# A change to a kernel

A Trainium2 kernel in Tile. Each change is traced through the code before it is run; then its result is given, and at the end why.

## The inputs

From the reference program:

~~~python
D_MODEL = 1024
BATCH = 1
SEQ = 1024
DEPTH = 1
HGRN_EXPAND = 128
HGRN_HEADS = D_MODEL // HGRN_EXPAND
HGRN_DK = HGRN_EXPAND
HGRN_DV = D_MODEL // HGRN_HEADS
HGRN_K_WIDTH = HGRN_HEADS * HGRN_DK
HGRN_V_WIDTH = HGRN_HEADS * HGRN_DV
CHUNK = 64
CONV_CH = D_MODEL
CONV_K = 31
D_FF = 2816
FFN_RESIDUAL = 0.5
N_MOD = 9
EPS = 1e-6
IN_SIZES = (HGRN_K_WIDTH, HGRN_K_WIDTH, HGRN_V_WIDTH, HGRN_V_WIDTH, 2 * CONV_CH, D_MODEL, D_MODEL)
IN_WIDTH = sum(IN_SIZES)
IN_SPLITS = tuple(int(s) for s in np.cumsum(IN_SIZES)[:-1])
kernel_name = "hybrid_hgrn2_conformer_macaron_adaln"
_drawn_inputs = setup_inputs
def setup_inputs(seed: int = 0) -> dict:
    key = jax.random.key(seed)
    ks = jax.random.split(key, 24)
    D, L = D_MODEL, DEPTH
    nrm = lambda k, shape, fan_in: jax.random.normal(k, shape, jnp.float32) * (fan_in ** -0.5)
    gain = lambda k, shape: 1.0 + 0.02 * jax.random.normal(k, shape, jnp.float32)
    small = lambda k, shape: 0.02 * jax.random.normal(k, shape, jnp.float32)
    return {
        "x": jax.random.normal(ks[0], (BATCH, SEQ, D), jnp.float32),
        "c": jax.random.normal(ks[1], (BATCH, D), jnp.float32),
        "ada_w": nrm(ks[2], (L, D, N_MOD * D), D),
        "ada_b": small(ks[3], (L, N_MOD * D)),
        "norm_ffn1": gain(ks[4], (L, D)),
        "ffn1_w_in": nrm(ks[5], (L, D, 2 * D_FF), D),
        "ffn1_w_out": nrm(ks[6], (L, D_FF, D), D_FF),
        "norm_mix": gain(ks[7], (L, D)),
        "mix_w_in": nrm(ks[8], (L, D, IN_WIDTH), D),
        "hgrn_lb": 0.1 * jax.random.normal(ks[9], (L + 1, HGRN_K_WIDTH), jnp.float32),
        "hgrn_g": gain(ks[10], (L, HGRN_V_WIDTH)),
        "hgrn_w_o": nrm(ks[11], (L, HGRN_V_WIDTH, D), HGRN_V_WIDTH),
        "conv_w": nrm(ks[12], (L, CONV_K, CONV_CH), CONV_K),
        "conv_b": small(ks[13], (L, CONV_CH)),
        "conv_ln_g": gain(ks[14], (L, CONV_CH)),
        "conv_ln_b": small(ks[15], (L, CONV_CH)),
        "conv_w_o": nrm(ks[16], (L, CONV_CH, D), CONV_CH),
        "mix_w_out": nrm(ks[17], (L, D, D), D),
        "norm_ffn2": gain(ks[18], (L, D)),
        "ffn2_w_in": nrm(ks[19], (L, D, 2 * D_FF), D),
        "ffn2_w_out": nrm(ks[20], (L, D_FF, D), D_FF),
        "norm_final": gain(ks[21], (D,)),
    }
def setup_inputs(seed=0):
    import zlib
    import numpy as np
    out = dict(_drawn_inputs(seed))
    spreads = {}
    factors = {'norm_ffn1': 6.824,
     'norm_mix': 7.402,
     'hgrn_lb': 8.0,
     'hgrn_g': 24.258,
     'conv_b': 64.0,
     'conv_ln_g': 64.0,
     'conv_ln_b': 64.0,
     'norm_ffn2': 25.134,
     'norm_final': 7.779}
    for name, (base, spread) in spreads.items():
        noise = np.random.default_rng([zlib.crc32(name.encode()), seed]).standard_normal(out[name].shape)
        drawn = base * np.exp(spread * noise) if base else spread * noise
        out[name] = __import__('jax').numpy.asarray(drawn.astype(out[name].dtype))
    for name, factor in factors.items():
        out[name] = (out[name] * factor).astype(out[name].dtype)
    return out
~~~

## The kernel

This version passes the check below.

~~~python
from contextlib import ExitStack, contextmanager
import numpy as np
import concourse.bass as bass
import concourse.tile as tile
from concourse import mybir
F32 = mybir.dt.float32
F32R = mybir.dt.float32r
U8 = mybir.dt.uint8
AF = mybir.ActivationFunctionType
ALU = mybir.AluOpType
PSUM = bass.MemoryType.PSUM
DRAM = bass.MemoryType.DRAM
P = 128
D = 1024
S = 1024
T = 512
NK = 8
NF = 22
NKK = 11
NH = 8
KC = 31
EPS = 1e-6
LEVELS = (1, 2, 4, 8, 16)
KS = ((0, 1, 2, 3, 4, 5, 6, 7), (4, 5, 6, 7, 0, 1, 2, 3))
C_N1, C_NM, C_N2, C_NF, C_LB, C_HG, C_CB, C_LG, C_LBI = 0, 8, 16, 24, 32, 48, 56, 64, 72
C_AB = 80
C_CW = 152
C_ID = C_CW + 8 * KC
C_END = C_ID + P
class Block:
    def __init__(self, tc, ctx, a, out):
        self.tc, self.nc, self.a, self.out = tc, tc.nc, a, out
        self.n = 0
        self.nq = None
        pool = lambda name, bufs, **kw: ctx.enter_context(tc.tile_pool(name=name, bufs=bufs, **kw))
        self.cp = pool("const", 1)
        self.hp = pool("hp", 16)
        self.rp = pool("raw", 3)
        self.sp = pool("small", 7)
        self.tp = pool("tiny", 3)
        self.pa = pool("pa", 4, space=PSUM)
        self.pb = pool("pb", 4, space=PSUM)
        self.dp = pool("spill", 1, space=DRAM)
    def nm(self, s):
        self.n += 1
        return f"{s}_{self.n}"
    @contextmanager
    def defer(self, n):
        keep = self.tc.cur_priority
        self.tc.cur_priority = keep + n
        yield
        self.tc.cur_priority = keep
    def half(self):
        return self.sp.tile([P, T], F32, tag="s", name=self.nm("s"))
    def stat(self):
        return self.nq.tile([P, T], F32, tag="n", name=self.nm("n")) if self.nq else self.half()
    def small(self, w):
        return self.tp.tile([P, w], F32, tag=f"t{w}", name=self.nm("t"))
    def hl(self):
        return self.hp.tile([P, 2, T], F32R, tag="h", name=self.nm("h"))
    def acc(self):
        return self.pa.tile([P, T], F32, tag="pa", name=self.nm("pa"))
    def bank(self):
        return self.pb.tile([P, T], F32, tag="pb", name=self.nm("pb"))
    def split(self, hi, lo, src, eng=None):
        self.nc.scalar.copy(hi, src)
        (eng or self.nc.vector).tensor_tensor(lo, src, hi.bitcast(F32), op=ALU.subtract)
    def weight(self, src):
        raw = self.rp.tile([P, D], F32, tag="raw", name=self.nm("raw"))
        self.nc.sync.dma_start(raw, src)
        hi = self.wp.tile([P, D], F32R, tag="w", name=self.nm("wh"))
        lo = self.wp.tile([P, D], F32R, tag="w", name=self.nm("wl"))
        self.split(hi, lo, raw)
        return hi, lo
    def mm3(self, ps, w, k, x, first, last):
        wh, wl = (t[:, k * P:(k + 1) * P] for t in w)
        mm = self.nc.tensor.matmul
        mm(ps, wh, x[:, 0, :], start=first, stop=False)
        mm(ps, wh, x[:, 1, :], start=False, stop=False)
        mm(ps, wl, x[:, 0, :], start=False, stop=last)
    def proj(self, ps, w, xs):
        for k in range(NK):
            self.mm3(ps, w, k, xs[k], k == 0, k == NK - 1)
    def setup(self):
        nc, a, cp = self.nc, self.a, self.cp
        self.par = cp.tile([P, C_END], F32, name="par")
        nc.sync.dma_start(self.par, a["par"])
        self.ident = self.par[:, C_ID:C_END]
        self.ones = cp.tile([P, P], F32, name="ones")
        nc.vector.memset(self.ones, 1.0)
        self.mean = cp.tile([P, P], F32, name="mean")
        nc.vector.memset(self.mean, 1.0 / D)
        self.mods = [cp.tile([P, NK], F32, name=f"mod{j}") for j in range(9)]
        self.gates = {}
    def col(self, base, k):
        return self.par[:, base + k:base + k + 1]
    def cond(self):
        nc = self.nc
        cs = self.xc.tile([P, D], F32, tag="cs", name="cs", bufs=1)
        nc.scalar.dma_start(cs, self.a["c"].partition_broadcast(P))
        sg = self.rp.tile([P, D], F32, tag="raw", name=self.nm("sg"))
        nc.scalar.activation(sg, cs, AF.Sigmoid)
        nc.vector.tensor_tensor(cs, cs, sg, op=ALU.mult)
        self.cs = cs
    def mod_load(self, j, k, pool, tag):
        raw = pool.tile([P, D], F32, tag=tag, name=self.nm("ada"))
        self.nc.sync.dma_start(raw, self.a["ada_w"][j * NK + k])
        return raw
    def mod(self, j, k, raw=None):
        if raw is None:
            raw = self.mod_load(j, k, self.rp, "raw")
        dst = self.mods[j][:, k:k + 1]
        self.nc.vector.scalar_tensor_tensor(raw, raw, 1.0, self.cs, op0=ALU.mult, op1=ALU.mult, accum_out=dst)
    def mod_bias(self, j, k0, k1):
        b = self.par[:, C_AB + j * NK + k0:C_AB + j * NK + k1]
        m = self.mods[j][:, k0:k1]
        self.nc.vector.tensor_tensor(m, m, b, op=ALU.add)
    def mod_gain(self, j, base, k0, k1):
        m = self.mods[j][:, k0:k1]
        self.nc.vector.scalar_tensor_tensor(m, m, 1.0, self.par[:, base + k0:base + k1], op0=ALU.add, op1=ALU.mult)
    def mod_half(self, j):
        self.nc.vector.tensor_scalar(self.mods[j], self.mods[j], 0.5, None, op0=ALU.mult)
    def rstd(self, ss, w, n):
        nc, V = self.nc, self.nc.vector
        v, y, z = self.small(w), self.small(w), self.small(w)
        V.tensor_scalar(v, ss, 1.0 / n, EPS, op0=ALU.mult, op1=ALU.add)
        nc.scalar.activation(z, v, AF.Sqrt)
        V.reciprocal(y, z)
        V.tensor_tensor(z, y, y, op=ALU.mult)
        V.tensor_tensor(z, z, v, op=ALU.mult)
        V.tensor_scalar(z, z, -0.5, 1.5, op0=ALU.mult, op1=ALU.add)
        V.tensor_tensor(y, y, z, op=ALU.mult)
        return y
    def rows(self, tot, n, bank=None):
        nc = self.nc
        bank = bank or self.bank
        ps = bank()
        for i in range(4):
            nc.tensor.matmul(ps[:, i:i + 1], tot[:, i * P:(i + 1) * P], self.ones[:, 0:1], start=True, stop=True)
        y = self.rstd(ps[:, 0:4], 4, n)
        dg = self.stat()
        for i in range(4):
            nc.vector.tensor_scalar(dg[:, i * P:(i + 1) * P], self.ident, y[:, i:i + 1], None, op0=ALU.mult)
        r = bank()
        nc.tensor.matmul(r, self.ones, dg, start=True, stop=True)
        return r
    def squares(self, xs, ks=range(NK)):
        nc = self.nc
        tot = self.stat()
        for n, k in enumerate(ks):
            x = xs[k]
            if n == 0:
                nc.scalar.activation(tot, x, AF.Square)
            else:
                q = self.stat()
                nc.scalar.activation(q, x, AF.Square)
                nc.vector.tensor_tensor(tot, tot, q, op=ALU.add)
        return tot
    def scaled(self, x, k, r, gain, shift):
        self.nc.vector.scalar_tensor_tensor(x, x, gain[:, k:k + 1], r, op0=ALU.mult, op1=ALU.mult)
        self.nc.scalar.activation(x, x, AF.Identity, bias=shift[:, k:k + 1])
    def norm_mod(self, xs, gain, shift, bank=None, ks=range(NK)):
        r = self.rows(self.squares(xs, ks), D, bank)
        for k, x in enumerate(xs):
            self.scaled(x, k, r, gain, shift)
    def parts(self, src, pool=None, tag="h", eng=None):
        t = (pool or self.hp).tile([P, 2, T], F32R, tag=tag, name=self.nm(tag))
        self.split(t[:, 0, :], t[:, 1, :], src, eng)
        return t
    def mmw(self, ps, w, i, x, first, last):
        wh, wl = w[:, 0, i * P:(i + 1) * P], w[:, 1, i * P:(i + 1) * P]
        mm = self.nc.tensor.matmul
        mm(ps, wh, x[:, 0, :], start=first, stop=False)
        mm(ps, wh, x[:, 1, :], start=False, stop=False)
        mm(ps, wl, x[:, 0, :], start=False, stop=last)
    def ffn(self, h, hctx, w_in, w_out, gate, warm, residual, between=None, done=None):
        nc, tc = self.nc, self.tc
        V, A = nc.vector, nc.scalar
        sub, add = ALU.subtract, ALU.add
        order = [f for i in range(NKK) for f in (i, NKK + i)]
        fs = order[:2]
        def tt(dst, a, b):
            V.tensor_tensor(dst, a, b, op=sub)
        def load(f):
            rs = []
            for b in range(2):
                rs.append(self.rp.tile([P, D], F32, tag="raw", name=self.nm("ra")))
                nc.sync.dma_start(rs[b], w_in[f, b])
            return rs
        def swiglu(a, b, dst):
            s = self.half()
            A.activation(s, a, AF.Silu)
            V.tensor_tensor(dst, b, s, op=ALU.mult)
        with ExitStack() as ctx:
            self.part(ctx, hq=8, bq=4, wp=11)
            wop = lambda src: self.parts(src, self.wp, "w")
            hq = lambda src: self.parts(src, self.hq, "hq")
            ws, banks, b1 = {}, {}, {}
            def warm_load(f):
                ws[f] = [[self.parts(r[:, i * T:(i + 1) * T], self.wp, "w", nc.gpsimd) for i in range(2)] for r in load(f)]
            def warm_parts(hh, k):
                b1[hh, k] = self.parts(h[0][k], self.bq, "bq") if hh == 0 and k < 4 else self.parts(h[hh][k])
            def warm_mm(f, hh, k):
                if k == 0:
                    banks[f, hh] = [self.acc() if f == fs[0] else self.bank() for _ in range(2)]
                for b in range(2):
                    self.mmw(banks[f, hh][b], ws[f][b][k // 4], k % 4, b1[hh, k], k == 0, k == NK - 1)
            gs = {f: [] for f in fs}
            def warm_end(hh):
                for f in fs:
                    g = self.half()
                    swiglu(*banks[f, hh], g)
                    gs[f].append(g)
            warm(fs, warm_load, warm_parts, warm_mm, warm_end)
            b11, b21, b22 = ([b1[hh, k0 + i] for i in range(4)] for hh, k0 in ((0, 0), (0, 4), (1, 4)))
            t1, t2, t3, t4 = [], [], [], []
            for i in range(4):
                x11, x12, x21, x22 = h[0][i], h[1][i], h[0][4 + i], h[1][4 + i]
                for o, x, y in ((x11, x12, x11), (x12, x22, x12), (x22, x22, x11), (x21, x21, x22)):
                    nc.gpsimd.tensor_tensor(o, x, y, op=sub)
                t2.append(hq(x22))
                t3.append(hq(x12))
                t1.append(self.parts(x11))
                t4.append(self.parts(x21))
            hctx.close()
            self.part(ctx, right=True, cq=14)
            cq = lambda: self.cq.tile([P, T], F32, tag="c", name=self.nm("c"))
            def product(ps, w, xs):
                for i in range(4):
                    self.mmw(ps, w, i, xs[i], i == 0, i == 3)
            def combos(i):
                (x11, x12), (x21, x22) = gs[i], gs[NKK + i]
                c3, c2, c4 = cq(), cq(), cq()
                tt(c3, x22, x12)
                put = lambda n, t: nc.sync.dma_start(self.b_dram[n][i], t)
                put(0, x11)
                put(1, x21)
                put(2, x22)
                tt(x12, x12, x11)
                tt(c2, x22, x12)
                tt(c4, x21, c2)
                put(3, x12)
                put(4, c2)
                put(5, c3)
                put(6, c4)
            def prepare(f):
                ra, rb = load(f)
                a11, a12, a21, a22 = ra[:, :T], ra[:, T:], rb[:, :T], rb[:, T:]
                w11, w12, w22 = wop(a11), wop(a12), wop(a22)
                V.tensor_tensor(a22, a21, a22, op=add)
                tt(a21, a11, a21)
                tt(a11, a22, a11)
                tt(a12, a12, a11)
                ws2, ws3, ws1, ws4 = wop(a11), wop(a21), wop(a22), wop(a12)
                return w11, w12, w22, ws1, ws2, ws3, ws4
            ops = None
            for n, f in enumerate(order):
                if f not in fs:
                    w11, w12, w22, ws1, ws2, ws3, ws4 = ops if ops else prepare(f)
                    ops = prepare(order[n + 1]) if n + 1 < NF else None
                    p1, p2, p3, p4, p5, p6, p7 = [self.acc() if (7 * n + i) % 2 == 0 else self.bank() for i in range(7)]
                    product(p1, w11, b11)
                    c11, c21, c22 = cq(), cq(), cq()
                    u = cq()
                    A.copy(u, p1)
                    product(p2, w12, b21)
                    V.tensor_tensor(c11, p2, u, op=add)
                    product(p3, ws2, t2)
                    V.tensor_tensor(u, p3, u, op=add)
                    product(p4, ws3, t3)
                    V.tensor_tensor(c22, p4, u, op=add)
                    product(p5, w22, t4)
                    V.tensor_tensor(c21, p5, c22, op=add)
                    swiglu(c11, c21, c21)
                    product(p6, ws1, t1)
                    V.tensor_tensor(c22, p6, c22, op=add)
                    V.tensor_tensor(u, p6, u, op=add)
                    product(p7, ws4, b22)
                    V.tensor_tensor(u, p7, u, op=add)
                    swiglu(u, c22, c22)
                    gs[f] = [c21, c22]
                if f >= NKK:
                    combos(f - NKK)
                if between is not None:
                    between(n)
        rctx, rctx0 = ExitStack(), ExitStack()
        with ExitStack() as ctx:
            self.part(ctx, oa=4, ob=3, br=5, sq=22, uq=4)
            self.part(rctx, right=True, xq=4)
            self.part(rctx0, right=True, xp=4)
            xt, xs = self.xtiles([self.xp, self.xq])
            for hh in range(2):
                for i in range(4):
                    nc.sync.dma_start(xt[hh][i], residual(hh, i))
            raw = lambda: self.hp.tile([P, D], F32, tag="h", name=self.nm("ar"))
            opa = lambda src: self.parts(src, self.oa, "oa")
            def opb(n, i):
                r = self.br.tile([P, T], F32, tag="br", name=self.nm("br"))
                nc.sync.dma_start(r, self.b_dram[n][i])
                return self.parts(r, self.ob, "ob")
            def block(i, m, last=False):
                r = self.rp.tile([P, D], F32, tag="raw", name=self.nm("raw")) if last else raw()
                nc.sync.dma_start(r[:, :T], w_out[i][:, m * T:(m + 1) * T])
                return r[:, :T]
            s1, s2 = {}, {}
            def a_s3(i):
                r = raw()
                nc.sync.dma_start(r, w_out[i])
                a11, a21 = r[:, :T], r[:, T:]
                a22 = block(NKK + i, 1)
                s1[i] = self.sq.tile([P, T], F32, tag="s1", name=self.nm("s1"), bufs=11)
                s2[i] = self.sq.tile([P, T], F32, tag="s2", name=self.nm("s2"), bufs=11)
                V.tensor_tensor(s1[i], a21, a22, op=add)
                V.tensor_tensor(s2[i], s1[i], a11, op=sub)
                V.tensor_tensor(a21, a11, a21, op=sub)
                return a21
            def a_s4(i):
                a12 = block(NKK + i, 0, True)
                V.tensor_tensor(a12, a12, s2[i], op=sub)
                return a12
            def product(bank, a, n, tail=1):
                banks = [bank() for _ in range(4)]
                for i0, i1 in [(i, i + 1) for i in range(NKK - tail)] + [(NKK - tail, NKK)]:
                    ops = [(i, opa(a(i)), opb(n, i)) for i in range(i0, i1)]
                    for j in range(4):
                        for i, w, x in ops:
                            self.mmw(banks[j], w, j, x, i == 0, i == NKK - 1)
                return banks
            def into(hh, k, src):
                x = xs[hh][k]
                V.scalar_tensor_tensor(x, src, gate[:, k:k + 1], x, op0=ALU.mult, op1=ALU.add)
            b = product(self.acc, lambda i: block(i, 0), 0)
            us = []
            with self.defer(60):
                for j in range(4):
                    us.append(self.uq.tile([P, T], F32, tag="u", name=self.nm("u")))
                    A.copy(us[j], b[j])
                    into(0, j, us[j])
            b = product(self.bank, lambda i: block(NKK + i, 0), 1)
            with self.defer(60):
                for j in range(4):
                    into(0, j, b[j])
            b = product(self.acc, a_s3, 5)
            with self.defer(60):
                for j in range(4):
                    into(1, 4 + j, b[j])
                    into(0, 4 + j, b[j])
            b = product(self.bank, lambda i: s2[i], 4)
            with self.defer(60):
                for j in range(4):
                    V.tensor_tensor(us[j], b[j], us[j], op=add)
                    into(0, 4 + j, us[j])
            with self.defer(160):
                for j in range(4):
                    into(1, j, us[j])
                    into(1, 4 + j, us[j])
            b = product(self.acc, lambda i: block(NKK + i, 1), 6)
            with self.defer(40):
                for j in range(4):
                    into(0, 4 + j, b[j])
            with self.defer(60):
                done(0, xt, xs, self.acc)
                rctx0.close()
            b = product(self.bank, lambda i: s1[i], 3)
            with self.defer(60):
                for j in range(4):
                    into(1, 4 + j, b[j])
                    into(1, j, b[j])
            b = product(self.acc, a_s4, 2, 3)
            for j in range(4):
                into(1, j, b[j])
        def finish():
            done(1, xt, xs, self.bank)
            rctx.close()
        return finish
    def part(self, ctx, right=False, **sizes):
        kw = {"side": "right"} if right else {}
        for name, bufs in sizes.items():
            setattr(self, name, ctx.enter_context(self.tc.tile_pool(name=self.nm(name), bufs=bufs, reuse_waits="tile", **kw)))
    def xtiles(self, pools=None):
        pools = pools or [self.xp] * 2
        ts = [[pools[h].tile([P, 2, T], F32, tag="x", name=self.nm("x")) for _ in range(4)] for h in range(2)]
        return ts, [[ts[h][k // 2][:, k % 2, :] for k in range(NK)] for h in range(2)]
    def role(self, tag, shape=(P, S), bufs=2):
        pool = self.up if tag in ("u", "fg", "k", "q", "og", "v") else self.vp
        return pool.tile(list(shape), F32, tag=tag, name=self.nm(tag), bufs=bufs)
    def column(self, hs, w, evac, halves=(0, 1)):
        for h in halves:
            ps = self.acc()
            self.proj(ps, w, hs[h])
            evac(ps, h, slice(h * T, (h + 1) * T))
    def silu_into(self, dst):
        return lambda ps, h, sl: self.nc.scalar.activation(dst[:, sl], ps, AF.Silu)
    def unit(self, c, hs, between=None):
        nc = self.nc
        V, A = nc.vector, nc.scalar
        w_in = self.a["mix_w_in"]
        sb = [None, None]
        u = self.role("u")
        fg, k, q, og = (self.role(n) for n in ("fg", "k", "q", "og"))
        v = self.role("v", bufs=1)
        def ev_ub(ps, h, sl):
            sb[h] = self.half()
            A.activation(sb[h], ps, AF.Sigmoid)
        def ev_ua(ps, h, sl):
            V.tensor_tensor(u[:, sl], ps, sb[h], op=ALU.mult)
        def ev_f(ps, h, sl):
            A.activation(fg[:, sl], ps, AF.Sigmoid)
            V.tensor_scalar(fg[:, sl], fg[:, sl], self.omlb[:, c:c + 1], self.lb[:, c:c + 1], op0=ALU.mult, op1=ALU.add)
            A.activation(k[:, sl], fg[:, sl], AF.Identity, bias=self.ones[:, 0:1], scale=-1.0)
        def ev_i(ps, h, sl):
            A.activation(v[:, sl], ps, AF.Copy, scale=float(P) ** -0.5)
        cols = [(40, ev_ub), (32, ev_ua), (8, ev_f), (0, self.silu_into(q)), (16, ev_i), (24, self.silu_into(og))]
        first = []
        if between is not None:
            first, cols = cols[:4], cols[4:]
            ws = [self.weight(w_in[i + c]) for i, _ in first]
            for w, (_, evac) in zip(ws, first):
                self.column(hs, w, evac, (0,))
            between()
            self.part(self.uctx, vp=2)
            for w, (_, evac) in zip(ws, first):
                self.column(hs, w, evac, (1,))
        for i, evac in cols:
            self.column(hs, self.weight(w_in[i + c]), evac)
            if i == 32:
                self.conv(c, u)
        if between is not None:
            self.conv(c, u)
        self.head(c, fg, k, v, q, og)
    def gate(self, j, hs):
        for b in range(2):
            def evac(ps, h, sl):
                s = self.half()
                self.nc.scalar.activation(s, ps, AF.Sigmoid)
                self.nc.sync.dma_start(self.g_dram[b][h][j], s)
            self.column(hs, self.weight(self.a["mix_w_in"][48 + 8 * b + j]), evac)
    def conv(self, c, u):
        nc, tc = self.nc, self.tc
        V = nc.vector
        keep = tc.cur_priority
        tc.cur_priority = keep + self.conv_delay
        uc = self.role("uc", bufs=1)
        cw = lambda i: self.par[:, C_CW + c * KC + i:C_CW + c * KC + i + 1]
        V.tensor_scalar(uc, u, cw(KC - 1), self.col(C_CB, c), op0=ALU.mult, op1=ALU.add)
        for j in range(1, KC):
            V.scalar_tensor_tensor(uc[:, j:], u[:, :S - j], cw(KC - 1 - j), uc[:, j:], op0=ALU.mult, op1=ALU.add)
        if c == 0:
            V.tensor_copy(self.usum, uc)
        else:
            V.tensor_tensor(self.usum, self.usum, uc, op=ALU.add)
        for h in range(2):
            nc.sync.dma_start(self.uc_dram[h][c], uc[:, h * T:(h + 1) * T])
        tc.cur_priority = keep
    def head(self, c, fg, k, v, q, og):
        nc = self.nc
        V, A, mm = nc.vector, nc.scalar, nc.tensor.matmul
        ch = lambda t, i: t[:, i * P:(i + 1) * P]
        att = self.atts[c % 2]
        for b in range(2):
            ps = self.bank()
            for i in range(4):
                mm(ch(ps, i), ch(k, 4 * b + i), ch(q, 4 * b + i), start=True, stop=True)
            V.copy_predicated(att[:, 4 * b:4 * b + 4, :],
                              self.mdiag.rearrange("p (a t) -> p a t", a=1).broadcast_to([P, 4, P]),
                              ps.rearrange("p (a t) -> p a t", a=4))
        qa, ff = self.role("qa"), self.role("ff", bufs=1)
        V.tensor_tensor(qa, q, fg, op=ALU.mult)
        f, at = fg, 0
        for m in (1, 2, 4, 8, 16, 32, 64):
            two = lambda t: t.rearrange("p (b two m) -> p b two m", two=2, m=m)
            ps = self.bank()
            for i in range(8):
                mm(ps[:, i * 64:(i + 1) * 64], ch(k, i), two(ch(qa, i))[:, :, 1, :], start=True, stop=True)
            nb = S // (2 * m)
            fb = f.rearrange("p (b two) -> p b two", two=2)
            qv, kv = two(qa)[:, :, 1, :], two(k)[:, :, 0, :]
            V.tensor_tensor(qv, qv, fb[:, :, 0:1].broadcast_to([P, nb, m]), op=ALU.mult)
            V.tensor_tensor(kv, kv, fb[:, :, 1:2].broadcast_to([P, nb, m]), op=ALU.mult)
            g = ff[:, at:at + nb]
            V.tensor_tensor(g, fb[:, :, 0], fb[:, :, 1], op=ALU.mult)
            f, at = g, at + nb
            if m <= 16:
                dst = att.rearrange("p c (n two m) -> p (c n) two m", two=2, m=m)[:, :, 1, :]
                V.copy_predicated(dst, self.masks[m].rearrange("p (n m) -> p n m", m=m),
                                  ps.rearrange("p (n m) -> p n m", m=m))
            elif m == 32:
                pr = ps.rearrange("p (c t) -> p c t", c=8)
                A.copy(att[0:32, :, 32:64], pr[0:32, :, 0:32])
                A.copy(att[64:96, :, 96:128], pr[64:96, :, 32:64])
            else:
                A.copy(att[0:64, :, 64:128], ps.rearrange("p (c t) -> p c t", c=8)[0:64])
        def turned(src, dst):
            for b in range(2):
                ps = self.bank()
                for i in range(4):
                    nc.tensor.transpose(ch(ps, i), ch(src, 4 * b + i), self.ident)
                A.copy(dst[:, b * T:(b + 1) * T], ps)
        vt, kt = self.role("vt", bufs=1), self.role("kt", bufs=1)
        turned(v, vt)
        turned(k, kt)
        states = [None]
        for b in range(2):
            ps = self.bank()
            for i in range(4):
                j = 4 * b + i
                if j == 7:
                    break
                mm(ch(ps, i), ch(kt, j), ch(vt, j), start=True, stop=True)
            for i in range(4):
                j = 4 * b + i
                if j == 7:
                    break
                st = self.role("st", (P, P), bufs=8)
                if j == 0:
                    A.copy(st, ch(ps, i))
                else:
                    V.scalar_tensor_tensor(st, states[j], f[:, j:j + 1], ch(ps, i), op0=ALU.mult, op1=ALU.add)
                states.append(st)
        ss = self.small(8)
        banks = []
        on = self.role("on", bufs=1)
        for b in range(2):
            ps = self.bank()
            for i in range(4):
                j = 4 * b + i
                mm(ch(ps, i), att[:, j, :], ch(vt, j), start=True, stop=(j == 0))
                if j > 0:
                    mm(ch(ps, i), ch(qa, j), states[j], start=False, stop=True)
            for i in range(4):
                j = 4 * b + i
                A.activation(ch(on, j), ch(ps, i), AF.Square, accum_out=ss[:, j:j + 1])
            banks.append(ps)
        r = self.rstd(ss, 8, P)
        for b in range(2):
            for i in range(4):
                j = 4 * b + i
                A.activation(ch(on, j), ch(banks[b], i), AF.Copy, scale=r[:, j:j + 1])
        for b in range(2):
            ps = self.bank()
            for i in range(4):
                nc.tensor.transpose(ch(ps, i), ch(on, 4 * b + i), self.ident)
            sl = slice(b * T, (b + 1) * T)
            V.scalar_tensor_tensor(og[:, sl], ps, self.col(C_HG, c), og[:, sl], op0=ALU.mult, op1=ALU.mult)
            nc.sync.dma_start(self.o_dram[b][c], og[:, sl])
    def lower_bound(self):
        nc = self.nc
        V = nc.vector
        b0, b1 = self.par[:, C_LB:C_LB + 8], self.par[:, C_LB + 8:C_LB + 16]
        mx, e0, e1 = self.small(8), self.cp.tile([P, 8], F32, name="lb"), self.cp.tile([P, 8], F32, name="omlb")
        V.tensor_tensor(mx, b0, b1, op=ALU.max)
        V.tensor_tensor(e0, b0, mx, op=ALU.subtract)
        V.tensor_tensor(e1, b1, mx, op=ALU.subtract)
        nc.scalar.activation(e0, e0, AF.Exp)
        nc.scalar.activation(e1, e1, AF.Exp)
        den = self.small(8)
        V.tensor_tensor(den, e0, e1, op=ALU.add)
        V.reciprocal(den, den)
        V.tensor_tensor(e0, e0, den, op=ALU.mult)
        V.tensor_scalar(e1, e0, -1.0, 1.0, op0=ALU.mult, op1=ALU.add)
        self.lb, self.omlb = e0, e1
    def run(self):
        nc, tc, a = self.nc, self.tc, self.a
        V, A = nc.vector, nc.scalar
        self.setup()
        self.x_dram = [[self.dp.tile([P, 2, T], F32, name=f"xd{h}{i}") for i in range(4)] for h in range(2)]
        self.o_dram = [[self.dp.tile([P, T], F32, name=f"od{h}{i}") for i in range(8)] for h in range(2)]
        self.g_dram = [[[self.dp.tile([P, T], F32, name=f"gd{b}{h}{i}") for i in range(8)] for h in range(2)] for b in range(2)]
        self.uc_dram = [[self.dp.tile([P, T], F32, name=f"ud{h}{i}") for i in range(8)] for h in range(2)]
        m = self.mods
        h2 = [None, None]
        self.b_dram = [[self.dp.tile([P, T], F32, name=f"bd{n}{i}") for i in range(NKK)] for n in range(7)]
        outer = ExitStack()
        with outer:
            self.part(outer, xc=1)
            self.lower_bound()
            self.cond()
            hctx = ExitStack()
            self.part(hctx, right=True, xp=8)
            xt, xs = self.xtiles()
            def warm(fs, load, parts, mm, end):
                ada = {}
                def mod_in(k):
                    ada[k] = [self.mod_load(j, k, p, t) for j, p, t in ((1, self.hp, "h"), (0, self.hq, "hq"))]
                def x_in(h):
                    for i in range(4):
                        nc.sync.dma_start(xt[h][i], a["x"][h, i])
                x_in(0)
                mod_in(0)
                load(fs[0])
                x_in(1)
                mod_in(1)
                mod_in(2)
                r = [self.rows(self.squares(xs[h]), D) for h in range(2)]
                for k in range(NK):
                    if k + 3 < NK:
                        mod_in(k + 3)
                    if k == 1:
                        load(fs[1])
                    for j in (1, 0):
                        self.mod(j, k, ada[k][1 - j])
                        self.mod_bias(j, k, k + 1)
                    self.mod_gain(1, C_N1, k, k + 1)
                    for h in range(2):
                        self.scaled(xs[h][k], k, r[h], m[1], m[0])
                        parts(h, k)
                        mm(fs[0], h, k)
                        if k == 2:
                            mm(fs[1], h, 0)
                            mm(fs[1], h, 1)
                        if k >= 2:
                            mm(fs[1], h, k)
                for h in range(2):
                    end(h)
            later = [(j, k) for j in (2, 4, 3, 5, 7, 6, 8) for k in range(NK)]
            def between(n):
                if n >= 3 and n < 17:
                    for j, k in later[(n - 3) * 4:(n - 2) * 4]:
                        self.mod(j, k)
                    if n % 2 == 0:
                        j = later[(n - 3) * 4][0]
                        self.mod_bias(j, 0, NK)
                        if j in (2, 8):
                            self.mod_half(j)
                        if j == 4:
                            self.mod_gain(j, C_NM, 0, NK)
                        if j == 7:
                            self.mod_gain(j, C_N2, 0, NK)
            def done(h, xt, xs, bank):
                for i in range(4):
                    nc.sync.dma_start(self.x_dram[h][i], xt[h][i])
                self.norm_mod(xs[h], m[4], m[3], bank, KS[h])
                h2[h] = [self.parts(x) for x in xs[h]]
            finish = self.ffn(xs, hctx, a["ffn1_w_in"], a["ffn1_w_out"], m[2], warm, lambda h, i: a["x"][h, i], between, done)
        lctx = ExitStack()
        self.part(lctx, lm=1)
        self.usum = self.lm.tile([P, S], F32, name="usum")
        with ExitStack() as ctx:
            self.part(ctx, wp=8, mp=1, up=2)
            self.uctx = ctx
            self.conv_delay = 1500
            msk = self.mp.tile([P, P + 512 * len(LEVELS)], U8, name="msk")
            raw = self.rp.tile([P, D], F32, tag="raw", name="rawmask")
            nc.sync.dma_start(raw[:, 0:P + 64 * len(LEVELS)], a["masks"])
            V.tensor_copy(msk[:, 0:P], raw[:, 0:P])
            for i in range(len(LEVELS)):
                V.tensor_copy(msk[:, P + 512 * i:P + 512 * (i + 1)].rearrange("p (c t) -> p c t", c=8),
                              raw[:, P + 64 * i:P + 64 * (i + 1)].rearrange("p (c t) -> p c t", c=1).broadcast_to([P, 8, 64]))
            self.mdiag = msk[:, 0:P]
            self.masks = {lv: msk[:, P + 512 * i:P + 512 * (i + 1)] for i, lv in enumerate(LEVELS)}
            self.atts = [self.mp.tile([P, 8, P], F32, name=f"att{i}") for i in range(2)]
            for t in self.atts:
                nc.gpsimd.memset(t, 0.0)
            gates = iter(range(NK))
            for c in range(NH):
                self.unit(c, h2, finish if c == 0 else None)
                for _ in range((0, 0, 1, 1, 1, 1, 1, 3)[c]):
                    self.gate(next(gates), h2)
        hctx = ExitStack()
        self.part(hctx, right=True, xp=8)
        with ExitStack() as inner:
            self.part(inner, wp=6, gt=3, yp=8, ol=8, ln=8, nq=3)
            xt, xs = self.merge()
        self.nq = None
        lctx.close()
        def warm(fs, load, parts, mm, end):
            for f in fs:
                load(f)
            for h in range(2):
                for k in range(NK):
                    parts(h, k)
                if h == 0:
                    self.norm_mod(xs[1], m[7], m[6])
                for f in fs:
                    for k in range(NK):
                        mm(f, h, k)
                end(h)
        def done(h, xt, xs, bank):
            r = self.rows(self.squares(xs[h], KS[h]), D, bank)
            for k in KS[h]:
                x = xs[h][k]
                V.scalar_tensor_tensor(x, x, self.col(C_NF, k), r, op0=ALU.mult, op1=ALU.mult)
                nc.sync.dma_start(self.out[h, k // 2, :, k % 2], x)
        self.ffn(xs, hctx, a["ffn2_w_in"], a["ffn2_w_out"], m[8], warm, lambda h, i: self.x_dram[h][i], None, done)()
    def gated(self, b, h, j):
        s = self.gt.tile([P, T], F32, tag="gt", name=self.nm("gt"))
        self.nc.sync.dma_start(s, self.g_dram[b][h][j])
        return s
    def merge(self):
        nc, a = self.nc, self.a
        V, A = nc.vector, nc.scalar
        m = self.mods
        ms = [[], []]
        def recurrent(h):
            os, z = [], []
            for k in range(NK):
                s = self.ol.tile([P, T], F32, tag="o", name=self.nm("o"))
                nc.sync.dma_start(s, self.o_dram[h][k])
                os.append(self.parts(s))
            for j in range(NK):
                w = self.weight(a["hgrn_w_o"][j])
                ps = self.acc()
                self.proj(ps, w, os)
                z.append(self.yp.tile([P, T], F32, tag="y", name=self.nm("y")))
                V.tensor_tensor(z[j], ps, self.gated(0, h, j), op=ALU.mult)
            return z
        def layer_norm(h):
            mu = self.bank()
            nc.tensor.matmul(mu, self.mean, self.usum[:, h * T:(h + 1) * T], start=True, stop=True)
            xc = [self.ln.tile([P, T], F32, tag="l", name=self.nm("l")) for _ in range(NK)]
            for k in range(NK):
                nc.sync.dma_start(xc[k], self.uc_dram[h][k])
                V.tensor_tensor(xc[k], xc[k], mu, op=ALU.subtract)
            r = self.rows(self.squares(xc), D)
            for k in range(NK):
                V.scalar_tensor_tensor(xc[k], xc[k], self.col(C_LG, k), r, op0=ALU.mult, op1=ALU.mult)
                A.activation(xc[k], xc[k], AF.Silu, bias=self.col(C_LBI, k))
            return xc
        def convolved(h, us, z):
            for j in range(NK):
                w = self.weight(a["conv_w_o"][j])
                ps = self.acc()
                self.proj(ps, w, us)
                g = self.gated(1, h, j)
                V.tensor_tensor(g, ps, g, op=ALU.mult)
                V.tensor_tensor(g, z[j], g, op=ALU.add)
                ms[h].append(self.parts(g))
        xt, xs = self.xtiles()
        def mixed(h):
            for i in range(4):
                nc.sync.dma_start(xt[h][i], self.x_dram[h][i])
            for j in range(NK):
                w = self.weight(a["mix_w_out"][j])
                ps = self.acc()
                self.proj(ps, w, ms[h])
                x = xs[h][j]
                V.scalar_tensor_tensor(x, ps, m[5][:, j:j + 1], x, op0=ALU.mult, op1=ALU.add)
            for i in range(4):
                nc.sync.dma_start(self.x_dram[h][i], xt[h][i])
        xc = layer_norm(0)
        for h in range(2):
            z = recurrent(h)
            us = [self.parts(x) for x in xc]
            if h == 0:
                xc = layer_norm(1)
            convolved(h, us, z)
            mixed(h)
            if h == 0:
                self.norm_mod(xs[0], m[7], m[6])
        return xt, xs
def block_kernel(tc, a, out):
    with ExitStack() as ctx:
        Block(tc, ctx, a, out).run()
def _masks():
    s = np.arange(P)[:, None]
    parts = [(s == np.arange(P)[None, :])]
    for m in LEVELS:
        n = np.arange(64)[None, :] // m
        ok = (s // (2 * m) == n) & (s % (2 * m) < m)
        parts.append(ok)
    return np.concatenate(parts, axis=1).astype(np.float32)
def _layout(i):
    cols = lambda v: v.reshape(-1, P).T
    def tiles(w):
        return w.reshape(NK, P, -1, P).transpose(2, 1, 0, 3).reshape(-1, P, D)
    def pairs(w):
        return w.reshape(NK, P, 2, NF, P).transpose(3, 2, 1, 0, 4).reshape(NF, 2, P, D)
    par = np.concatenate(
        [cols(i[n]) for n in ("norm_ffn1", "norm_mix", "norm_ffn2", "norm_final", "hgrn_lb", "hgrn_g", "conv_b",
                              "conv_ln_g", "conv_ln_b", "ada_b")]
        + [i["conv_w"][0].reshape(KC, NK, P).transpose(2, 1, 0).reshape(P, NK * KC), np.eye(P, dtype=np.float32)], axis=1)
    return {
        "x": i["x"][0].T.reshape(4, 2, P, 2, T).transpose(3, 0, 2, 1, 4),
        "c": i["c"].reshape(D),
        "par": par,
        "masks": _masks(),
        "ada_w": i["ada_w"][0].T.reshape(72, P, D),
        "ffn1_w_in": pairs(i["ffn1_w_in"][0]),
        "ffn1_w_out": i["ffn1_w_out"][0].reshape(NF, P, D),
        "mix_w_in": tiles(i["mix_w_in"][0]),
        "hgrn_w_o": tiles(i["hgrn_w_o"][0]),
        "conv_w_o": tiles(i["conv_w_o"][0]),
        "mix_w_out": tiles(i["mix_w_out"][0]),
        "ffn2_w_in": pairs(i["ffn2_w_in"][0]),
        "ffn2_w_out": i["ffn2_w_out"][0].reshape(NF, P, D),
    }
def kernel(**inputs):
    import concourse.bacc as _bacc
    from concourse.bass_utils import run_bass_kernel_spmd as _run
    nc = _bacc.Bacc("TRN2", target_bir_lowering=False, num_devices=1, dynamic_dma_scratch_size=1024)
    arrays, aps = {}, {}
    for name, v in _layout({n: np.asarray(v) for n, v in inputs.items()}).items():
        v = np.ascontiguousarray(v)
        arrays[f"in_{name}_dram"] = v
        aps[name] = nc.dram_tensor(f"in_{name}_dram", v.shape, mybir.dt.from_np(v.dtype), kind="ExternalInput").ap()
    out = nc.dram_tensor("out_0_dram", (2, 4, P, 2, T), F32, kind="ExternalOutput").ap()
    aps["out"] = out
    with tile.TileContext(nc) as tc:
        block_kernel(tc, aps, out)
    r = _run(nc, [arrays], core_ids=[0])
    y = r.results[0]["out_0_dram"].reshape(2, 4, P, 2, T)
    y = y.transpose(1, 3, 2, 0, 4).reshape(1, D, S)
    return np.ascontiguousarray(y.transpose(0, 2, 1))
~~~

## The check

Each version is built for the chip and then run in the instruction-level simulator with its race detector on. The run must end, and the outputs must be finite and agree with the reference within bounds. A version can fail by a data race, a semaphore race, a deadlock, NaN or inf, wrong values, a read of memory that it has not written, or a refusal by the build. The simulator fills memory that was never written with NaN and refuses most reads of bytes that still belong to an earlier tile. Tile gives a tile its slot at its first write; tiles of one tag take their slots in the order in which the code first writes them, while other ready work may be reordered; a deadlock over slots is found when the kernel is built.

## Change 1, to the kernel above

~~~diff
--- before.py
+++ after.py
@@ -120,16 +120,17 @@
         self.nc.vector.scalar_tensor_tensor(m, m, 1.0, self.par[:, base + k0:base + k1], op0=ALU.add, op1=ALU.mult)
     def mod_half(self, j):
         self.nc.vector.tensor_scalar(self.mods[j], self.mods[j], 0.5, None, op0=ALU.mult)
-    def rstd(self, ss, w, n):
+    def rstd(self, parts, w, n):
         nc, V = self.nc, self.nc.vector
         v, y, z = self.small(w), self.small(w), self.small(w)
-        V.tensor_scalar(v, ss, 1.0 / n, EPS, op0=ALU.mult, op1=ALU.add)
+        step = w // len(parts)
+        for i, ss in enumerate(parts):
+            V.tensor_scalar(v[:, i * step:(i + 1) * step], ss, 1.0 / n, EPS, op0=ALU.mult, op1=ALU.add)
         nc.scalar.activation(z, v, AF.Sqrt)
         V.reciprocal(y, z)
-        V.tensor_tensor(z, y, y, op=ALU.mult)
+        V.scalar_tensor_tensor(z, y, -0.5, y, op0=ALU.mult, op1=ALU.mult)
         V.tensor_tensor(z, z, v, op=ALU.mult)
-        V.tensor_scalar(z, z, -0.5, 1.5, op0=ALU.mult, op1=ALU.add)
-        V.tensor_tensor(y, y, z, op=ALU.mult)
+        V.scalar_tensor_tensor(y, z, 1.5, y, op0=ALU.add, op1=ALU.mult)
         return y
     def rows(self, tot, n, bank=None):
         nc = self.nc
@@ -137,7 +138,9 @@
         ps = bank()
         for i in range(4):
             nc.tensor.matmul(ps[:, i:i + 1], tot[:, i * P:(i + 1) * P], self.ones[:, 0:1], start=True, stop=True)
-        y = self.rstd(ps[:, 0:4], 4, n)
+        return self.spread(self.rstd([ps[:, 0:4]], 4, n), bank)
+    def spread(self, y, bank):
+        nc = self.nc
         dg = self.stat()
         for i in range(4):
             nc.vector.tensor_scalar(dg[:, i * P:(i + 1) * P], self.ident, y[:, i:i + 1], None, op0=ALU.mult)
@@ -531,7 +534,7 @@
                 j = 4 * b + i
                 A.activation(ch(on, j), ch(ps, i), AF.Square, accum_out=ss[:, j:j + 1])
             banks.append(ps)
-        r = self.rstd(ss, 8, P)
+        r = self.rstd([ss], 8, P)
         for b in range(2):
             for i in range(4):
                 j = 4 * b + i
@@ -591,7 +594,16 @@
                 x_in(1)
                 mod_in(1)
                 mod_in(2)
-                r = [self.rows(self.squares(xs[h]), D) for h in range(2)]
+                r = []
+                for h in range(2):
+                    sums = [(self.acc, self.bank)[h]() for _ in range(4)]
+                    for k in range(NK):
+                        q = self.half()
+                        A.activation(q, xs[h][k], AF.Square)
+                        for i in range(4):
+                            nc.tensor.matmul(sums[i][:, 0:1], q[:, i * P:(i + 1) * P], self.ones[:, 0:1],
+                                             start=k == 0, stop=k == NK - 1)
+                    r.append(self.spread(self.rstd([t[:, 0:1] for t in sums], 4, D), self.bank))
                 for k in range(NK):
                     if k + 3 < NK:
                         mod_in(k + 3)
~~~

### Trace

1. Hunks in order.
- `rstd`: takes a list `parts`, writes `v` in slices of `step = w // len(parts)`, and folds the Newton step from four VectorE ops into three. Tiles `v, y, z` keep tag `t{w}` in pool `tiny` (3 bufs).
- `rows`/`spread`: the tail of `rows` moves into `spread(y, bank)`, and `rows` passes `[ps[:, 0:4]]`.
- `head`: `rstd([ss], 8, P)`.
- First `warm`: the two `rows(squares(...))` calls give way to four PSUM tiles `sums` per half (tag `pa` for h=0, tag `pb` for h=1), eight `q` tiles per half (tag `s`), 32 one-column matmuls per half, and `spread(..., self.bank)` (tag `pb`).

2. Does the new `rstd` give the same value? Old: z = y·y·v, z = −0.5z + 1.5, y = y·z. New: `scalar_tensor_tensor(z, y, -0.5, y, mult, mult)` gives −0.5y². `tensor_tensor(z, z, v)` gives −0.5y²v. `scalar_tensor_tensor(y, z, 1.5, y, add, mult)` gives (1.5 − 0.5y²v)·y. The expression is identical up to rounding. All operands are SBUF tiles starting at partition 0, so both inputs start in one quadrant. `z` is read by `reciprocal` before it is overwritten, a dependency Tile tracks.

3. Slicing. One part with w=4 gives step 4 and `v[:, 0:4]`. One part with w=8 gives step 8 and `v[:, 0:8]`. Four parts with w=4 give step 1, and `v[:, i:i+1]` is written from `sums[i][:, 0:1]` for i=0..3. All four columns are written before `Sqrt` reads `v`. Each `tensor_scalar` has one PSUM input and an fp32 SBUF output, which VectorE allows.

4. `spread`. It receives `bank` as an argument; in `rows`, `bank = bank or self.bank` has already run. `dg`, the four diagonal writes and `matmul(r, self.ones, dg)` are unchanged. `self.nq` is None during the first `warm`, so `stat()` yields tag `s`.

5. The new sums. `matmul(sums[i][:, 0:1], q[:, i*128:(i+1)*128], ones[:, 0:1])` computes lhsT.T @ rhs, shape [128 tokens, 1], summed over the 128 feature partitions of chunk k. Both inputs are fp32 in SBUF and the output is fp32 in PSUM. k=0 has start=True, k=1..7 accumulate, k=7 has stop=True. The total runs over 1024 features, matching n=D. Do the four open groups clear each other's bits? The Trainium skill, PSUM — Partial Sum Buffer, warns that a `first_mm` clears the `has_written` bits of the whole bank holding its output, on the quadrants it writes, so two groups open at once in one bank and quadrant that both use it would break. Here each group has its own [128, 512] fp32 tile, 2 KiB per partition, one whole bank, and `sums = [... for _ in range(4)]` keeps them apart. Only column 0 is written and only column 0 is read. `xs[h][k]` is filled by `x_in(0)` and `x_in(1)` before the loop, and `scaled` overwrites it later in program order, after the Square reads.

6. Tag `s`, 7 slots. Each `q` is released after its four matmuls. For h=0, eight `q` tiles and one `dg` pass through; the eighth `q` needs the first released, which needs only `pa` slots. For h=1 the `q` tiles need their matmuls to get `pb` slots, which is the open question.

7. Tag `pa`, 4 slots. Nothing in `setup`, `lower_bound`, `cond` or `warm_load` takes `pa` or `pb` earlier. h=0 takes pa slots 1–4 for `sums[0..3]`. They are released after the four `tensor_scalar` reads in `rstd`. The later `warm_mm(fs[0], h, 0)` takes two `acc()` for each half, 4 in all, held until `warm_end`. That count fits exactly.

8. Tag `pb`, 4 slots, in the order of first writes.
- h=0: `spread(..., self.bank)` writes `r[0]`. One slot is held.
- h=1: `(self.acc, self.bank)[1]()` four times; at k=0 the matmuls first write `sums[0]`, `sums[1]`, `sums[2]`, `sums[3]`.
- `spread` writes `r[1]`.
- At k=2, `mm(fs[1], 0, 0)` and `mm(fs[1], 1, 0)` take two `bank()` each.

With `r[0]` resident, `sums[0..2]` fill slots 2–4. `sums[3]` of h=1 needs a release.

9. Who can release for `sums[3]`?
- `r[0]` is read by `self.scaled(xs[0][k], k, r[0], ...)` for k=0..7, so it is free only after the k=7 read.
- `sums[0]` of h=1 is read by `tensor_scalar(v[:, 0:1], sums[0][:, 0:1])` alone. That read needs the k=0..7 matmuls into `sums[0]`, and so needs all eight `q` tiles written. It does not need `sums[3]`'s data.

So the slot could come from `sums[0]`, provided the scheduler runs its eight matmuls ahead of the blocked `sums[3]` matmul.

10. Can all eight `q` tiles of h=1 be written? Each `q_k` is read by the i=3 matmul into `sums[3]`, which has no slot. No `q_k` is released while that holds. Tag `s` has `pool("small", 7)`: `q_0..q_6` take all 7 slots, once the `dg` of h=0 is released after the `r[0]` matmul. `q_7` is the eighth and gets no slot. The k=7 matmuls into `sums[0..2]` cannot run, the `tensor_scalar` reads of those tiles cannot run, and none of the three is released.

11. The other exit, `r[0]`. Can `scaled(xs[0][k], ..., r[0])` run for all k without `r[1]`? The `scaled` op needs `mods[1][:, k]` and `mods[0][:, k]`, hence `ada[k]` loads. These come in tag `h` of `hp` (16 slots) for j=1 and tag `hq` (8 slots) for j=0. `mod_in(0..7)` writes exactly 8 `hq` tiles, so they fit. Tag `h` write order: ada 0, 1, 2; trip k=0: ada3, `b1[1,0]` (`b1[0,0]` goes to `bq`); trip k=1: ada4, `b1[1,1]`; and so on. Tiles of one tag are first written in code order. `b1[1,0] = self.parts(h[1][0])` reads `xs[1][0]` after `scaled` with `r[1]`, which waits on `rstd` of h=1, hence on `sums[3]`. So ada4 in tag `h`, written after `b1[1,0]`, cannot be loaded. `mod(1, 4)` does not run, `scaled(xs[0][4], 4, r[0], m[1], ...)` does not run, and `r[0]` stays held.

12. The cycle: `sums[3]` (h=1) waits for a `pb` slot. `sums[0..2]` wait for `q_7`, which waits for an `s` slot that only the `sums[3]` matmuls free. `r[0]` waits for `mods[1][:, 4]`, which waits for ada4, which follows `b1[1,0]`, which needs `r[1]`, which needs `sums[3]`. Both exits return to the blocked tile.

13. Remaining places. The other callers of `rows` allocate two banks in the old order: `ps`, released after one read, then `r`. In `head`, `ss = self.small(8)` plus three `t8` tiles need four tiles in 3 slots; `ss` is released after the single write of `v`, before `y` is first written, since the write order is v, z, y. No SBUF pool grows.

14. Weighing. The arithmetic, operands and accumulation groups hold. The `pb` demand is five live tiles on four slots, and steps 10 and 11 close both releases whatever order the scheduler picks. The forecast is a deadlock over slots, reported when the kernel is built.

Verdict before the run: it deadlocks (chance of passing: 6 in 100).

### Result

The version deadlocked.

~~~text
DeadlockException: Deadlock detected!
Tile pb_49_393 (needed by I-399, InstMatmult from kernel.py::604) is waiting for a slot of tag 'pb' of pool 'pb' (bufs=4); all of that tag's slots are held by pb_45_388, pb_46_390, pb_47_391, pb_48_392.
Tile s_57_436 (needed by I-437, InstActivation from kernel.py::602) is waiting for a slot of tag 's' of pool 'small' (bufs=7); all of that tag's slots are held by s_50_394, s_51_400, s_52_406, s_53_412, s_54_418, s_55_424, s_56_430.
Tile ra_141_946 (needed by I-947, InstDMACopy from kernel.py::191) is waiting for a slot of tag 'raw' of pool 'raw' (bufs=3); all of that tag's slots are held by ra_131_915, ra_132_917, ra_140_944.
Tile w_136_932 (needed by I-933, InstTensorCopy from kernel.py::66) is waiting for a slot of tag 'w' of pool 'wp_16' (bufs=11); all of that tag's slots are held by w_133_919, w_134_922, w_135_925, w_21_295, w_22_298, w_23_301, w_24_304, w_75_504, w_76_507, w_77_510, w_78_513.
If the tiles on a line above must be live at the same time, raise bufs= for their tag or give some of them another tag.
  line 810, in kernel: with tile.TileContext(nc) as tc:
~~~

## Trying a fix

Steps 8 to 12 found this. Tile pb_49_393 is `sums[3]` of the second half; pb_45_388 is `r[0]`, and pb_46_390 to pb_48_392 are `sums[0..2]`. Tile s_57_436 is `q_7`. The sums need slots outside `pb`; `pa` frees four after the first `rstd`.

~~~diff
--- before.py
+++ after.py
@@ -597,5 +597,5 @@
                 r = []
                 for h in range(2):
-                    sums = [(self.acc, self.bank)[h]() for _ in range(4)]
+                    sums = [self.acc() for _ in range(4)]
                     for k in range(NK):
                         q = self.half()
~~~

The second half's four sums reuse the `pa` slots once the first half's four reads into `v` are done; those reads need nothing later. Eight `q` tiles then pass through seven slots. The two tiles `r` sit in `pb` and leave two slots for `banks[fs[1], 0]`, as in the passing kernel; its second pair waits for both to be released after trip 7. The `pa` banks of `fs[0]` follow the sums. A hidden fault elsewhere is the small remaining risk. Chance of passing: 93 in 100.

The patched version passed the check.

The build confirms that the sums of both halves fit tag `pa`, and the run confirms in the simulator, not on a chip, that no further fault shows. The patch cures the fault and keeps the four-part `rstd` and `spread`. It gives up an overlap: the second half's matmuls into its sums now wait for the first half's four reads.

## Why change 1 failed

Two rules decide it. A tile's slot is released only after all its accesses. As the check states, a tile gets its slot at its first write, and tiles of one tag are first written in code order.

In the passing kernel `rows` released `ps` after one read, so at most `r[0]` and one more tile stood in `pb` when `r[1]` came. Raising `bufs` of `pb` alone, as the message suggests, is no way out, since `pa` and `pb` together take all 8 banks.

On a chip. The build stops while the instructions are being ordered, so no program exists and nothing reaches a chip.

The trace in hindsight. Steps 8 to 11 decided it, and the message lists the holders and waiters of steps 8 to 10. Step 11's order in tag `h` recounts correctly from the code, but the message does not name that chain.

Step 3 says "Each `tensor_scalar` has one PSUM input". In the `head` call the input `ss` is `self.small(8)`, an SBUF tile, so that op has none. The finding is unaffected.

The patched version keeps the new `rstd`, `spread` and the four accumulators per half, and its outputs agree with the reference within the bounds. Apart from the sentence of step 3 corrected above, that bears out steps 2 to 5 together in the simulator, the four-part slicing included, though no run tested one hunk alone. The trace named no second fault.

To carry over. When a change opens several PSUM accumulators at once under one tag, add them to the tiles of that tag still held by later readers and compare the total with `bufs`. If it exceeds `bufs`, follow each holder's release, including the input tiles that wait on the blocked matmul.
